# A change to a kernel

A Trainium2 kernel in raw Bass. Each change is traced through the code before it is run; then its result is given, and at the end why.

## The inputs

From the reference program:

~~~python
D_MODEL = 1024
BATCH = 1
SEQ = 512
DEPTH = 2
GRID_W = 64
CTX_LEN = 256
EPS = 1e-6
F_GROUPS = 4
F_GROUP_DIM = D_MODEL // 16
F_WIDTH = F_GROUPS * F_GROUP_DIM
M_HEADS = 4
M_HEAD_DIM = 3 * D_MODEL // 32
M_WIDTH = M_HEADS * M_HEAD_DIM
M_CHUNK = 64
K_CONV = 5
A_HEADS = 4
A_NOPE = 64
A_ROPE = 32
A_V = 3 * D_MODEL // 32
A_WIDTH = A_HEADS * A_V
Q_LORA = D_MODEL // 4
KV_LORA = D_MODEL // 8
Q_BLOCK = 128
ROPE_THETA = 10000.0
MLP_HIDDEN = 4 * D_MODEL
IN_WIDTHS = (F_WIDTH, M_WIDTH, M_WIDTH, M_WIDTH, M_WIDTH, 4 * M_HEADS, Q_LORA, KV_LORA, A_ROPE)
IN_WIDTH = F_WIDTH + 4 * M_WIDTH + 4 * M_HEADS + Q_LORA + KV_LORA + A_ROPE
MIX_WIDTH = F_WIDTH + M_WIDTH + A_WIDTH
N_META = 16
MIX_WIDTH_2 = D_MODEL
FOX_WIDTH = MIX_WIDTH_2 // 2
RET_WIDTH = MIX_WIDTH_2 - FOX_WIDTH
FOX_HEAD_DIM = 64
FOX_HEADS = FOX_WIDTH // FOX_HEAD_DIM
RET_HEADS = 4
RET_HEAD_DIM = RET_WIDTH // RET_HEADS
D_FF = -(-8 * D_MODEL // (3 * 256)) * 256
BLOCK_Q = 128
RET_CHUNK = 128
def setup_inputs(seed=0):
    out = dict(first_inputs(seed))
    for name, value in second_inputs(seed + 1).items():
        if name != "x":
            out[name + "_2"] = value
    return out
def setup_inputs(seed=0):
    import zlib
    import numpy as np
    out = dict(_drawn_inputs(seed))
    spreads = {}
    factors = {'g_norm1': 7.477,
     'g_norm2': 2.779,
     'g_mlstm': 8.0,
     'g_q_norm': 8.0,
     'g_kv_norm': 8.0,
     'ret_gn_2': 4.704,
     'ffn_norm_2': 2.848}
    for name, (base, spread) in spreads.items():
        noise = np.random.default_rng([zlib.crc32(name.encode()), seed]).standard_normal(out[name].shape)
        drawn = base * np.exp(spread * noise) if base else spread * noise
        out[name] = __import__('jax').numpy.asarray(drawn.astype(out[name].dtype))
    for name, factor in factors.items():
        out[name] = (out[name] * factor).astype(out[name].dtype)
    return out
~~~

## The kernel

This version passes the check below. Parts that the changes do not touch are left out, as marked.

~~~python
from contextlib import ExitStack, contextmanager
import numpy as np
import concourse.bass as bass
from concourse import mybir
F32 = mybir.dt.float32
F32R = mybir.dt.float32r
ALU = mybir.AluOpType
ACT = mybir.ActivationFunctionType
AX = mybir.AxisListType
P = 128
D = 1024
KT = D // P
# ... lines 13 to 77 left out
        self.sem, self.base = sem, 0
    def at(self, n):
        return self.base + n
# ... lines 81 to 252 left out
        self.arena, self.at = tensor, start
# ... lines 254 to 264 left out
class Modulation:
# ... lines 266 to 312 left out
    def finish(self, dve):
        core, v, l = self.core, self.core.nc.vector, self.l
        step = Steps(dve, self.steps)
        b0, b1 = self.first, self.first + self.count - self.lead
        dve.wait_ge(core.mod_done, 2 * (self.base + self.count))
        b = core.param[:, P_BMOD + l * MOD_BLOCKS + b0:P_BMOD + l * MOD_BLOCKS + b1]
        mod = core.mod[:].rearrange("p s k c -> p (s k) c")[:, b0:b1, :]
        step(v.tensor_tensor(mod, core.mod_sum[:, b0 + self.lead:b1 + self.lead, :], b[:, :, None].to_broadcast([P, b1 - b0, 2]), ALU.add))
        for n, (g, scale) in enumerate(((P_G1, 1), (P_G2, 4))):
            if b0 <= scale * KT < b1:
                gn = core.param[:, g + l * KT:g + (l + 1) * KT]
                step(v.scalar_tensor_tensor(core.gain[:, n, :, :], core.mod[:, scale, :, :], 1.0,
                                            gn[:, :, None].to_broadcast([P, KT, 2]), ALU.add, ALU.mult))
        self.n = step.n
# ... lines 327 to 341 left out
def setup(core):
# ... lines 343 to 346 left out
    with core.space("mod_ring", [P, MOD_RING * BLOCK]) as ring, core.space("silu_rows", [P, 4, D]) as rows, \
            core.space("sq", [P, 2, ALL]) as tmp:
        mod = Modulation(core, 0, 0, MOD_FIRST, ring[:], rows[:])
        with nc.Block(no_gpsimd_drain=True) as block:
# ... lines 351 to 372 left out
            def _(dve):
# ... lines 374 to 383 left out
                mod.finish(dve)
# ... lines 385 to 509 left out
def out_projection(core, h, mix, tokens, gates, groups, tmp, mod=None):
# ... lines 511 to 514 left out
    with nc.Block(no_gpsimd_drain=True) as block:
# ... lines 516 to 553 left out
        def _(dve):
# ... lines 555 to 569 left out
            if mod:
                dve.wait_ge(core.free.sem, core.free.at(BUFS + OUT_BLOCKS))
                mod.finish(dve)
# ... lines 573 to 579 left out
def squared_relu_mlp(core, norm, acts, tokens, gates, groups, mods):
# ... lines 581 to 586 left out
    with ExitStack() as ctx:
# ... lines 588 to 594 left out
        with nc.Block(no_gpsimd_drain=True) as block:
# ... lines 596 to 649 left out
            def _(dve):
# ... lines 651 to 674 left out
                if mods:
                    dve.wait_ge(core.free.sem, core.free.at(BUFS + QUARTERS * per))
                    mod.finish(dve)
# ... lines 678 to 838 left out
def fourier(core, arena, acts, mix, tokens, norm, l, mod_first, mods):
# ... lines 840 to 853 left out
    with nc.Block(no_gpsimd_drain=True) as block:
# ... lines 855 to 903 left out
        def _(dve):
# ... lines 905 to 912 left out
            if mods:
                mod.all_sums(dve)
                mod.finish(dve)
# ... lines 916 to 923 left out
def latent_attention(core, arena, acts, l, mix, ctx_queries):
# ... lines 925 to 960 left out
    turned_in = core.counter("turned_probs_copied")
# ... lines 962 to 965 left out
    with nc.Block(no_gpsimd_drain=True) as block:
# ... lines 967 to 977 left out
        def _(pe):
# ... lines 979 to 1016 left out
            def scores(u):
                h, t, s0, s1 = units[u]
                if u >= 2:
                    pe.wait_ge(expd.sem, expd.at(u - 1))
                out = core.buf(u)
                for c0 in range(s0 * P, s1 * P, 512):
                    c1 = min(c0 + 512, s1 * P)
                    last = nc.tensor.matmul(out[:, c0 - s0 * P:c1 - s0 * P], qt[0:A_QK, h, t * P:(t + 1) * P],
                                            kt[0:A_QK, h, c0:c1], start=True, stop=True)
                last.then_inc(scored.sem, 1)
            def turn(u):
                h, t, s0, s1 = units[u]
                pe.wait_ge(expd.sem, expd.at(u + 1))
                if u >= 1:
                    pe.wait_ge(turned_in.sem, turned_in.at(u))
                for s in range(s1 - s0):
                    last = nc.tensor.transpose(core.ps[:, 4 + s // 4, (s % 4) * P:(s % 4 + 1) * P],
                                               probs[:, u % 3, s * P:(s + 1) * P], core.ident(P))
                last.then_inc(turned.sem, 1)
            def weigh(u):
                h, t, s0, s1 = units[u]
                pe.wait_ge(turned_in.sem, turned_in.at(u + 1))
                if u >= 2:
                    pe.wait_ge(written.sem, written.at(u - 1))
                for s in range(s0, s1):
                    last = nc.tensor.matmul(core.ps[:, 6 + u % 2, 0:A_V],
                                            probs_t[:, u % 2, (s - s0) * P:(s - s0 + 1) * P],
                                            v[:, s, h * A_V:(h + 1) * A_V], start=s == s0, stop=s == s1 - 1)
                last.then_inc(summed_v.sem, 1)
            scores(0)
            for u in range(len(units)):
                if u + 1 < len(units):
                    scores(u + 1)
                if u:
                    weigh(u - 1)
                turn(u)
            weigh(len(units) - 1)
# ... lines 1054 to 1062 left out
        def _(act):
# ... lines 1064 to 1087 left out
            def exponents(u):
                h, t, s0, s1 = units[u]
                act.wait_ge(peak.sem, peak.at(u + 1))
                if u >= 3:
                    act.wait_ge(turned.sem, turned.at(u - 2))
                nc.scalar.activation(probs[:, u % 3, 0:(s1 - s0) * P], core.buf(u)[:, 0:(s1 - s0) * P], ACT.Exp,
                                     bias=top[:, u:u + 1], accum_out=total[:, u:u + 1]).then_inc(expd.sem, 1)
            exponents(0)
            for u, (h, t, s0, s1) in enumerate(units):
# ... lines 1097 to 1099 left out
                nc.scalar.activation(probs_t[:, u % 2, 0:(s1 - s0) * P],
                                     core.ps[:, 4:6, :].rearrange("p b n -> p (b n)")[:, 0:(s1 - s0) * P],
                                     ACT.Copy).then_inc(turned_in.sem, 1)
                if u + 1 < len(units):
                    exponents(u + 1)
# ... lines 1105 to 1110 left out
        def _(dve):
# ... lines 1112 to 1153 left out
            def finish(u):
                h, t, s0, s1 = units[u]
                dve.wait_ge(summed_v.sem, summed_v.at(u + 1))
                nc.vector.tensor_scalar(y[:, t, h * A_V:(h + 1) * A_V], core.ps[:, 6 + u % 2, 0:A_V],
                                        inv[:, u:u + 1], None, ALU.mult).then_inc(written.sem, 1)
            peak_of(0)
            for u in range(len(units)):
# ... lines 1161 to 1163 left out
                if u:
                    finish(u - 1)
                dve.wait_ge(expd.sem, expd.at(u + 1))
                step(nc.vector.reciprocal(inv[:, u:u + 1], total[:, u:u + 1]))
            finish(len(units) - 1)
# ... lines 1169 to 1171 left out
    for s, k in ((tables, 48), (lora_in, 32), (rotated, 1), (squared, 3), (summed, 2), (root, 2), (normed, 2), (qk_psum, 2 * A_HEADS + TT),
                 (qk_copied, 2 * A_HEADS + TT), (scored, n), (peak, n), (expd, n), (turned, n), (turned_in, n),
# ... lines 1174 to 1191 left out
def mlstm_inputs(core, arena, acts, l, m, acc):
# ... lines 1193 to 1204 left out
    turned_in = core.counter("values_copied")
# ... lines 1206 to 1209 left out
    act_chain, exponents = core.counter("gate_act_steps"), core.counter("gate_exponents")
# ... lines 1211 to 1215 left out
    with nc.Block(no_gpsimd_drain=True) as block:
# ... lines 1217 to 1224 left out
        def _(pe):
            def turn(n):
                pe.wait_ge(core.free.sem, core.free.at(BUFS + heads2 + n + 2))
                if n:
                    pe.wait_ge(turned_in.sem, turned_in.at(n))
                for t in range(TT):
                    last = nc.tensor.transpose(out_t[:, t * P:(t + 1) * P], flat[:, n % 2, t * P:(t + 1) * P],
                                               core.ident(P))
                last.then_inc(turned.sem, 1)
            for j in range(MLSTM_BLOCKS):
# ... lines 1235 to 1237 left out
                if j > heads2 + 1:
                    turn(j - heads2 - 2)
            turn(turns - 1)
            pe.wait_ge(turned_in.sem, turned_in.at(turns))
# ... lines 1242 to 1251 left out
        def _(act):
# ... lines 1253 to 1290 left out
            act.wait_ge(exponents.sem, exponents.at(1))
# ... lines 1292 to 1294 left out
        def _(dve):
# ... lines 1296 to 1339 left out
            def gates_end():
# ... lines 1341 to 1346 left out
                v.tensor_scalar(m.top, m.peak, -1.0, None, ALU.mult).then_inc(exponents.sem, 1)
# ... lines 1348 to 1364 left out
            for n in range(turns):
# ... lines 1366 to 1373 left out
                if n >= 3:
                    c = (n - 3) * P
                    nc.vector.tensor_copy(m.out_gate[:, :, c:c + P], by_t).then_inc(turned_in.sem, 1)
# ... lines 1377 to 1383 left out
                last.then_inc(turned_in.sem, 1)
# ... lines 1385 to 1397 left out
    exponents.close(1)
# ... lines 1399 to 1402 left out
    turned_in.close(turns)
    k_turned.close(TT)
def mlstm(core, arena, scratch, m, mix, ctx_out):
# ... lines 1406 to 1446 left out
    with nc.Block(no_gpsimd_drain=True) as block:
# ... lines 1448 to 1465 left out
        def _(pe):
# ... lines 1467 to 1475 left out
            def weigh(u):
                d, i, t = steps_all[u]
                n = n_out(u)
                if n >= 2:
                    pe.wait_ge(w_exp.sem, w_exp.at(n - 1))
                mask = core.const[:, C_UPPER:C_UPPER + P] if d == 0 else core.const[:, C_LOWER:C_LOWER + P]
                nc.tensor.matmul(core.ps[:, n % 2, :], core.ident(P), mask[:, None, :].to_broadcast([P, M_HEADS, P]),
                                 start=True, stop=False)
                for h in range(M_HEADS):
                    last = nc.tensor.matmul(core.ps[:, n % 2, h * P:(h + 1) * P], select[0:ROWS, d * M_HEADS + h, :],
                                            tile(m.top, t), start=False, stop=h == M_HEADS - 1)
                last.then_inc(weights_p.sem, 1)
                if n >= 2:
                    pe.wait_ge(scored.sem, scored.at(n - 1))
                for h in range(M_HEADS):
                    last = nc.tensor.matmul(core.ps[:, 2 + n % 2, h * P:(h + 1) * P], tile(m.k[0:M_DIM, h, :], t),
                                            tile(m.q[0:M_DIM, h, :], t), start=True, stop=True)
                last.then_inc(scores_p.sem, 1)
# ... lines 1494 to 1522 left out
            weigh(outs[0])
            for u in range(len(steps_all)):
                n = n_out(u)
                if u in outs and n + 1 < len(outs):
                    weigh(outs[n + 1])
# ... lines 1528 to 1658 left out
FOX_SLOT, FOX_LAST = 5, 18
# ... lines 1660 to 1662 left out
SCORE_SLOTS, SUM_SLOTS = (19, 21, 24, 28), (20, 22, 25, 29)
# ... lines 1664 to 1670 left out
def hybrid_mixers(core, arena, acts, norm, l, h_hi, h_lo):
# ... lines 1672 to 1677 left out
    reuse = Alloc(qk_ring.rearrange("p r n -> p (r n)"))
    y_ret, score = reuse(LT + 1, RET_HEADS * RET_DIM), reuse(LT + 1, SEQ2)
    y_fox = a(LT + 1, FOX_HEADS * FOX_DIM)
    flat = a(2, SEQ2)
    norm.tmp = flat
    fv = a(LT + 1, FOX_HEADS * FOX_DIM)
    probs = a(3, 2 * (2 * P + META))
    early = Alloc(probs.rearrange("p r n -> p (r n)"))
    lf, tmp = (early(1, SEQ2)[0:FOX_HEADS, 0, :] for _ in range(2))
    c_row = a(1, SEQ2)[0:FOX_HEADS, 0, :]
    probs_t = a(2, 6 * P)
    top, total, inv = (a(1, (LT + 1) * FOX_HEADS)[:, 0, :] for _ in range(3))
    qk = a(2 * RET_HEADS, SEQ2)
    cos, sin = a(1, SEQ2)[:, 0, :], a(1, SEQ2)[:, 0, :]
    decay = a(RET_HEADS, SEQ2)
    rv, gate = a(LT + 1, 2, RET_DIM), a(LT + 1, 2, RET_DIM)
    work = a(2, SEQ2)
    sig = a(1, SEQ2)[:, 0, :]
    gain = a(1, RET_HEADS)[:, 0, :]
    mean, var = a(RET_HEADS, LT + 1), a(RET_HEADS, LT + 1)
    sq_buf = work.rearrange("p a b -> p (a b)")[:, 0:(LT + 1) * RET_DIM].rearrange("p (t n) -> p t n", t=LT + 1)
    half = RET_DIM // 2
    ret_scale, fox_scale = float(RET_DIM) ** -0.5, float(FOX_DIM) ** -0.5
    real_keys = lambda t: (t + 1) * P if t < LT else 0
    units = []
    for p in range(MIX_HEADS):
        for t in (0, 1):
            units.append(((2 * p, 2 * p + 1), t))
        for t in (2, 3):
            units += [((2 * p,), t), ((2 * p + 1,), t)]
        units.append(((2 * p, 2 * p + 1), LT))
    n_units = len(units)
    per_pair = n_units // MIX_HEADS
    rows = lambda u: TOKEN_TILES[units[u][1]][1]
    real = lambda u: real_keys(units[u][1])
    heads_of = lambda u: enumerate(units[u][0])
    size = lambda u: len(units[u][0])
    column = lambda u: sum(len(hs) for hs, _ in units[:u])
    columns = lambda ap, u: ap[0:rows(u), column(u):column(u) + size(u)]
    slot_unit = lambda j, s: 2 * (j - FOX_SLOT) + s
    is_unit = lambda u: 0 <= u < n_units
    pairs = [(LT, 0, LAT, META), (LT, LAT, META, 0)] + [(s, s * P, LAT - s * P, 0) for s in range(LT)]
    ret_part = lambda j: divmod(j - RET_FIRST, 4) if j >= RET_FIRST else (None, None)
    fox_part = lambda j: divmod(j - 1, 3) if 1 <= j < RET_FIRST else (None, None)
    is_v = lambda j: fox_part(j)[1] == 2
    is_rv, is_gate = (lambda j: ret_part(j)[1] == 2), (lambda j: ret_part(j)[1] == 3)
# ... lines 1724 to 1730 stand in the diff
    scored, peak, expd = core.counter("scores_ready"), core.counter("row_max_ready"), core.counter("probs_ready")
    turned, turned_in = core.counter("probs_turned"), core.counter("turned_probs_copied")
    summed_v, written = core.counter("attention_ready"), core.counter("attention_written")
    summed_c = core.counter("c_ready")
    block_turned, block_copied = core.counter("values_turned"), core.counter("values_copied")
    tables, rotated = core.counter("tables_in"), core.counter("ret_rotated")
    gate_in, scores_p = core.counter("ret_gate_in"), core.counter("ret_scores")
    weighted, summed = core.counter("ret_weighted"), core.counter("ret_sums")
    copied, moment, root = core.counter("ret_copied"), core.counter("ret_variance"), core.counter("ret_root")
    ready, tail = core.counter("ret_ready"), core.counter("ret_tail_cleared")
    y_turned, y_copied, hi_done = core.counter("y_turned"), core.counter("y_copied"), core.counter("y_hi_ready")
    score_ps = core.ps[:, 4:6, :].rearrange("p b n -> p (b n)")
    area = core.ps[:, 6:8, :].rearrange("p b n -> p (b n)")
    sums_at = 6 * P
    with nc.Block(no_gpsimd_drain=True) as block:
        @block.sync
        def _(sp):
            core.feed(sp, MIX_BLOCKS)
        @block.gpsimd
        def _(pool):
            pool.dma_start(cos, dram["ret_cos"]).then_inc(tables.sem, 16)
            pool.dma_start(sin, dram["ret_sin"]).then_inc(tables.sem, 16)
            pool.dma_start(decay, dram["ret_decay"]).then_inc(tables.sem, 16)
            for h in range(RET_HEADS):
                pool.dma_start(gain[:, h:h + 1], dram["ret_gn"][l, 0, h * P:(h + 1) * P][:, None]).then_inc(tables.sem, 16)
            pool.wait_ge(core.added.sem, core.added.at(0))
            pool.memset(fq[FOX_DIM:FOX_DIM + 1, :, :, :], 1.0).then_inc(ones_in.sem, 1)
            pool.wait_ge(ones_in.sem, ones_in.at(1))
            pool.memset(gate[:, LT, :, :], 0.0).then_inc(tail.sem, 1)
            pool.wait_ge(summed_c.sem, summed_c.at(1))
            for h in range(FOX_HEADS):
                p, e = divmod(h, 2)
                if p >= RING_PAIRS:
                    pool.wait_ge(expd.sem, expd.at((p - RING_PAIRS + 1) * per_pair))
                pool.dma_start(fk[FOX_DIM:FOX_DIM + 1, p % RING_PAIRS, e, :], c_row[h:h + 1, :]).then_inc(
                    (c_in if p < RING_PAIRS else c_late).sem, 16)
            pool.wait_ge(written.sem, written.at(n_units))
            pool.memset(y_ret[:, LT, :], 0.0).then_inc(tail.sem, 1)
        @block.tensor
        def _(pe):
            norm.on_pe(pe)
            free = lambda j: pe.wait_ge(core.free.sem, core.free.at(j + 1))
            def area_free(units_done, blocks_done, sums_done):
                if units_done:
                    pe.wait_ge(written.sem, written.at(units_done))
                if blocks_done:
                    pe.wait_ge(block_copied.sem, block_copied.at(blocks_done))
                if sums_done:
                    pe.wait_ge(copied.sem, copied.at(sums_done))
            def scores(u):
                c, n = TOKEN_TILES[units[u][1]]
                if u >= 1:
                    pe.wait_ge(expd.sem, expd.at(u))
                r = real(u)
                mask = core.const[:, C_LOWER:C_LOWER + P]
                for e, h in heads_of(u):
                    slot = h // 2 % RING_PAIRS
                    if h // 2 < RING_PAIRS:
                        pe.wait_ge(c_in.sem, c_in.at(16 * 2 * RING_PAIRS))
                    else:
                        pe.wait_ge(c_late.sem, c_late.at(16 * (FOX_HEADS - 2 * RING_PAIRS)))
                    out, qs = score_ps[:, e * 512:], fq[0:FOX_DIM + 1, slot, h % 2, c:c + n]
                    ks = fk[0:FOX_DIM + 1, slot, h % 2, :]
                    if r:
                        nc.tensor.matmul(out[:, 0:r], qs, ks[:, 0:r], start=True, stop=False)
                        nc.tensor.matmul(out[:, r - P:r], core.ident(P), mask, start=False, stop=True)
                    last = nc.tensor.matmul(out[0:n, r:r + META], qs, ks[:, LAT:SEQ2], start=True, stop=r > 0)
                    if not r:
                        last = nc.tensor.matmul(out[0:n, 0:META], core.ident(META), mask[0:META, 0:META], start=False,
                                                stop=True)
                last.then_inc(scored.sem, 1)
            def turn(u, blocks_done):
                n, r = rows(u), real(u)
                pe.wait_ge(expd.sem, expd.at(u + 1))
                area_free(u, blocks_done, 0)
                for e, _ in heads_of(u):
                    p0, a0 = e * (r + META), e * (r + P)
                    for s in range(r // P):
                        nc.tensor.transpose(area[:, a0 + s * P:a0 + (s + 1) * P],
                                            probs[:, u % 3, p0 + s * P:p0 + (s + 1) * P], core.ident(P))
# ... lines 1811 to 1819 stand in the diff
                    for s in range(r // P):
                        nc.tensor.matmul(out, probs_t[:, u % 2, a0 + s * P:a0 + (s + 1) * P], fv[:, s, hc],
                                         start=s == 0, stop=False)
                    last = nc.tensor.matmul(out, probs_t[0:META, u % 2, a0 + r:a0 + r + n], fv[0:META, LT, hc],
                                            start=r == 0, stop=True)
                last.then_inc(summed_v.sem, 1)
# ... lines 1826 to 1832 stand in the diff
                n = h * len(pairs) + i
                c, kr = TOKEN_TILES[s]
                if n >= 2:
                    pe.wait_ge(weighted.sem, weighted.at(n - 1))
                if i == 0:
                    pe.wait_ge(rotated.sem, rotated.at(2 * h + 2))
                    pe.wait_ge(expd.sem, expd.at(n_units))
                nc.tensor.matmul(core.ps[0:kr, 4 + n % 2, 0:nq], qk[:, 2 * h + 1, c:c + kr],
                                 qk[:, 2 * h, q0:q0 + nq], start=True, stop=True).then_inc(scores_p.sem, 1)
            def ret_sums(h, blocks_done):
                pe.wait_ge(weighted.sem, weighted.at((h + 1) * len(pairs)))
                area_free(n_units, blocks_done, h)
                for t, (c, tr) in enumerate(TOKEN_TILES):
                    keys = [LT] + (list(range(t + 1)) if t < LT else [])
                    for i, s in enumerate(keys):
                        kr = TOKEN_TILES[s][1]
                        last = nc.tensor.matmul(area[0:tr, t * P:(t + 1) * P], score[0:kr, s, c:c + tr],
                                                rv[0:kr, s, h % 2, :], start=i == 0, stop=i == len(keys) - 1)
                last.then_inc(summed.sem, 1)
            product_pair(core, pe, 0, 0, UNROLL, KT, acts, SEQ2, free, norm.wait_tile(pe))
            pe.wait_ge(ones_in.sem, ones_in.at(1))
            for j in range(2, MIX_BLOCKS):
                w = core.arrived(pe, 0, j)
                free(j)
                blocks_done = sum(b < j - 1 for b in to_turn)
# ... lines 1858 to 1876 stand in the diff
            turn_block(MIX_BLOCKS - 1, RET_HEADS)
            pe.wait_ge(core.free.sem, core.free.at(BUFS + MIX_BLOCKS))
            for b, y in enumerate((y_fox, y_ret)):
                if b:
                    pe.wait_ge(ready.sem, ready.at(RET_HEADS))
                for t, (c, tr) in enumerate(TOKEN_TILES):
                    n = b * (LT + 1) + t
                    if n >= 4:
                        pe.wait_ge(y_copied.sem, y_copied.at(n - 3))
                    for i in range(4):
                        last = nc.tensor.transpose(core.ps[:, n % 4, i * P:i * P + tr], y[0:tr, t, i * P:(i + 1) * P],
                                                   core.ident(tr))
                    last.then_inc(y_turned.sem, 1)
        @block.scalar
        def _(act):
            norm.on_act(act)
            step = Steps(act, act_chain)
            def forget_gates():
                bias = core.param[0:FOX_HEADS, P_BF + l:P_BF + l + 1]
                g = core.buf(0)[0:FOX_HEADS, :]
                step(nc.scalar.activation(like_psum(lf, SEQ2), in_psum(g, SEQ2), ACT.Identity, bias=bias))
                nc.scalar.activation(like_psum(tmp, SEQ2), in_psum(g, SEQ2), ACT.Abs, bias=bias).then_inc(core.free.sem, 1)
                act.wait_ge(core.free.sem, core.free.at(BUFS + 1))
                step(nc.scalar.activation(tmp, tmp, ACT.Exp, scale=-1.0))
                step(nc.scalar.activation(tmp, tmp, ACT.Ln, bias=core.ones[0:FOX_HEADS, 0:1]))
            def evacuate(j):
                if j in rotates:
                    return
                core.computed(act, 0, j)
                if by_dve(j - 1):
                    act.wait_ge(core.free.sem, core.free.at(BUFS + j))
                p, part = fox_part(j)
                if part in (0, 1):
                    dst = (fq, fk)[part]
                    for e in range(2):
                        last = nc.scalar.activation(like_psum(dst[0:FOX_DIM, p % RING_PAIRS, e, :], SEQ2),
                                                    in_psum(core.buf(j)[e * FOX_DIM:(e + 1) * FOX_DIM, :], SEQ2),
                                                    ACT.Copy, scale=(fox_scale, 1.0)[part])
                    last.then_inc(core.free.sem, 1)
                elif is_v(j) or is_rv(j):
                    n = to_turn.index(j)
                    if n >= 2:
                        act.wait_ge(block_turned.sem, block_turned.at(n - 1))
                    nc.scalar.activation(like_psum(flat[:, n % 2, :], SEQ2), in_psum(core.buf(j), SEQ2),
                                         ACT.Copy).then_inc(core.free.sem, 1)
                elif is_gate(j):
                    h = ret_part(j)[0]
# ... lines 1924 to 1927 left out
            def exponents(u):
                n, w = rows(u), real(u) + META
                act.wait_ge(peak.sem, peak.at(u + 1))
                if u >= 3:
                    act.wait_ge(turned.sem, turned.at(u - 2))
                for e, _ in heads_of(u):
                    c = column(u) + e
                    last = nc.scalar.activation(probs[0:n, u % 3, e * w:(e + 1) * w], score_ps[0:n, e * 512:e * 512 + w],
                                                ACT.Exp, bias=top[0:n, c:c + 1], accum_out=total[0:n, c:c + 1])
                last.then_inc(expd.sem, 1)
            def copy_probs(u):
                n, r = rows(u), real(u)
                act.wait_ge(turned.sem, turned.at(u + 1))
                if u >= 2:
                    act.wait_ge(summed_v.sem, summed_v.at(u - 1))
                width = size(u) * (r + P)
                by_head = lambda ap: ap[:, 0:width].rearrange("p (e n) -> p e n", e=size(u))
                dst = probs_t[:, u % 2, :]
                if r:
                    nc.scalar.activation(by_head(dst)[:, :, 0:r], by_head(area)[:, :, 0:r], ACT.Copy)
                nc.scalar.activation(by_head(dst[0:META, :])[:, :, r:r + n], by_head(area[0:META, :])[:, :, r:r + n],
                                     ACT.Copy).then_inc(turned_in.sem, 1)
            def copy_sums(h):
                act.wait_ge(summed.sem, summed.at(h + 1))
                act.wait_ge(tail.sem, tail.at(2))
                token_major_copies(lambda o, i: nc.scalar.activation(o, i, ACT.Copy), area,
                                   y_ret[:, :, h * RET_DIM:(h + 1) * RET_DIM]).then_inc(copied.sem, 1)
            def roots(h):
                act.wait_ge(moment.sem, moment.at(h + 1))
                nc.scalar.activation(var[:, h, :], var[:, h, :], ACT.Sqrt, bias=core.eps[:, 0:1],
                                     scale=1.0 / RET_DIM).then_inc(root.sem, 1)
            def copy_hi(n):
                b, t = divmod(n, LT + 1)
                c, tr = TOKEN_TILES[t]
                act.wait_ge(y_turned.sem, y_turned.at(n + 1))
                nc.scalar.activation(h_hi[:, 4 * b:4 * b + 4, c:c + tr],
                                     core.ps[:, n % 4, :].rearrange("p (i n) -> p i n", i=4)[:, :, 0:tr],
                                     ACT.Copy).then_inc(hi_done.sem, 1)
            for j in range(1, MIX_BLOCKS + 1):
                u = slot_unit(j, 0)
                if is_unit(u):
                    exponents(u)
                if j == 1:
                    core.part_hi(act, 0, j + 1)
                    core.computed(act, 0, 0)
                    forget_gates()
# ... lines 1974 to 1984 stand in the diff
                        roots(SUM_SLOTS.index(j))
            for n in range(2 * (LT + 1)):
                copy_hi(n)
                if n == 2:
                    roots(RET_HEADS - 1)
        @block.vector
        def _(dve):
            v = nc.vector
            norm.on_dve(dve, norm.tmp)
            step = Steps(dve, chain)
            bc = lambda ap: ap[:, :, None].to_broadcast([P, LT + 1, RET_DIM])
            lo, hi = slice(0, half), slice(half, RET_DIM)
            def forget_sums():
                dve.wait_ge(act_chain.sem, act_chain.at(3))
                step(v.scalar_tensor_tensor(lf, lf, 0.0, tmp, ALU.min, ALU.subtract))
                meta, reals = slice(LAT, SEQ2), slice(0, LAT)
                step(v.tensor_tensor_scan(tmp[:, meta], lf[:, meta], lf[:, meta], 0.0, ALU.add, ALU.bypass))
                step(v.tensor_tensor_scan(tmp[:, reals], lf[:, reals], lf[:, reals], tmp[:, SEQ2 - 1:SEQ2], ALU.add,
                                          ALU.bypass))
                v.tensor_scalar(c_row, tmp, -1.0, None, ALU.mult).then_inc(summed_c.sem, 1)
            def peak_of(u):
                n, w = rows(u), real(u) + META
                dve.wait_ge(scored.sem, scored.at(u + 1))
                src = score_ps[0:n, 0:w]
                if size(u) == 2:
                    src = score_ps[0:n, :].rearrange("p (e n) -> p e n", e=2)[:, :, 0:w]
                v.tensor_reduce(columns(top, u), src, AX.X, ALU.max, negate=True).then_inc(peak.sem, 1)
            def finish(u):
                n, t, c = rows(u), units[u][1], column(u)
                dve.wait_ge(summed_v.sem, summed_v.at(u + 1))
                for e, h in heads_of(u):
                    last = v.tensor_scalar(y_fox[0:n, t, h * FOX_DIM:(h + 1) * FOX_DIM],
                                           area[0:n, sums_at + e * FOX_DIM:sums_at + (e + 1) * FOX_DIM],
                                           inv[0:n, c + e:c + e + 1], None, ALU.mult)
                last.then_inc(written.sem, 1)
            def invert(u):
                dve.wait_ge(expd.sem, expd.at(u + 1))
                step(v.reciprocal(columns(inv, u), columns(total, u)))
            def rotate(j):
                n = rotates.index(j)
                core.computed(dve, 0, j)
                if n == 0:
                    dve.wait_ge(tables.sem, tables.at(16 * (3 + RET_HEADS)))
                    dve.wait_ge(core.free.sem, core.free.at(BUFS + j))
                pv = lambda r: in_psum(core.buf(j)[r, :], SEQ2)
                step(v.tensor_tensor(like_psum(work[:, 0, :], SEQ2), pv(slice(0, P)), like_psum(cos, SEQ2), ALU.mult))
# ... lines 2031 to 2037 left out
            def gate_flat(j):
                h, n = ret_part(j)[0], to_turn.index(j)
                dve.wait_ge(gate_in.sem, gate_in.at(h + 1))
                dve.wait_ge(core.free.sem, core.free.at(BUFS + j))
                dve.wait_ge(block_turned.sem, block_turned.at(n - 1))
                v.scalar_tensor_tensor(like_psum(flat[:, n % 2, :], SEQ2), in_psum(core.buf(j), SEQ2), gain[:, h:h + 1],
                                       like_psum(sig, SEQ2), ALU.mult, ALU.mult).then_inc(core.free.sem, 1)
            def copy_block(j):
                n = to_turn.index(j)
                dve.wait_ge(block_turned.sem, block_turned.at(n + 1))
                if is_v(j):
                    p = fox_part(j)[0]
                    dst = fv[:, :, p * P:(p + 1) * P]
                else:
                    h = ret_part(j)[0]
                    dst = (rv if is_rv(j) else gate)[:, :, h % 2, :]
                    if is_rv(j) and h >= 2:
                        dve.wait_ge(summed.sem, summed.at(h - 1))
                    if is_gate(j) and h == 0:
                        dve.wait_ge(tail.sem, tail.at(1))
                token_major_copies(v.tensor_copy, area, dst).then_inc(block_copied.sem, 1)
                dve.wait_ge(block_copied.sem, block_copied.at(n + 1))
            def weight_scores(h):
                if h:
                    dve.wait_ge(summed.sem, summed.at(h))
                for i, (s, q0, nq, c) in enumerate(pairs):
                    n, kr = h * len(pairs) + i, TOKEN_TILES[s][1]
                    dve.wait_ge(scores_p.sem, scores_p.at(n + 1))
                    v.scalar_tensor_tensor(score[0:kr, s, q0:q0 + nq], core.ps[0:kr, 4 + n % 2, 0:nq], ret_scale,
                                           decay[0:kr, h, c:c + nq], ALU.mult, ALU.mult).then_inc(weighted.sem, 1)
            def group_norm(h):
                o = y_ret[:, :, h * RET_DIM:(h + 1) * RET_DIM]
                dve.wait_ge(copied.sem, copied.at(h + 1))
                step(v.tensor_reduce(mean[:, h, :], o, AX.X, ALU.add))
                step(v.tensor_scalar(mean[:, h, :], mean[:, h, :], 1.0 / RET_DIM, None, ALU.mult))
                step(v.tensor_tensor(o, o, bc(mean[:, h, :]), ALU.subtract))
                step(v.tensor_tensor(sq_buf, o, o, ALU.mult))
                v.tensor_reduce(var[:, h, :], sq_buf, AX.X, ALU.add).then_inc(moment.sem, 1)
                step(v.tensor_tensor(o, o, gate[:, :, h % 2, :], ALU.mult))
                dve.wait_ge(root.sem, root.at(h + 1))
                step(v.reciprocal(var[:, h, :], var[:, h, :]))
                v.tensor_tensor(o, o, bc(var[:, h, :]), ALU.mult).then_inc(ready.sem, 1)
                dve.wait_ge(ready.sem, ready.at(h + 1))
            def rest(n):
                b, t = divmod(n, LT + 1)
                c, tr = TOKEN_TILES[t]
                dve.wait_ge(hi_done.sem, hi_done.at(n + 1))
                v.tensor_tensor(h_lo[:, 4 * b:4 * b + 4, c:c + tr],
                                core.ps[:, n % 4, :].rearrange("p (i n) -> p i n", i=4)[:, :, 0:tr],
# ... lines 2087 to 2097 stand in the diff
                    forget_sums()
                if j - 1 in rotates:
# ... lines 2100 to 2109 stand in the diff
                    copy_block(j - 1)
                if is_unit(u + 1):
                    invert(u + 1)
                if j in SUM_SLOTS:
                    group_norm(SUM_SLOTS.index(j))
            for n in range(2 * (LT + 1)):
                rest(n)
            chain.close(step.n)
    core.close(MIX_BLOCKS, MIX_BLOCKS)
    norm.close()
    n_turn, n_pairs = len(to_turn), RET_HEADS * len(pairs)
    for s in (scored, peak, expd, turned, turned_in, summed_v, written):
        s.close(n_units)
    for s, k in ((act_chain, 3), (c_in, 16 * 2 * RING_PAIRS), (c_late, 16 * (FOX_HEADS - 2 * RING_PAIRS)), (ones_in, 1), (summed_c, 1),
                 (block_turned, n_turn), (block_copied, n_turn), (tables, 16 * (3 + RET_HEADS)), (rotated, len(rotates)),
                 (gate_in, RET_HEADS), (scores_p, n_pairs), (weighted, n_pairs), (summed, RET_HEADS),
                 (copied, RET_HEADS), (moment, RET_HEADS), (root, RET_HEADS), (ready, RET_HEADS), (tail, 2),
                 (y_turned, 2 * (LT + 1)), (y_copied, 2 * (LT + 1)), (hi_done, 2 * (LT + 1))):
        s.close(k)
def load_meta(core):
    nc = core.nc
    meta = core.counter("meta_in")
    sq = Squares(core, SEQ2)
    with core.space("sq", [P, 2, ALL]) as tmp:
        with nc.Block(no_gpsimd_drain=True) as block:
            @block.sync
            def _(sp):
                sp.dma_start(core.x[:, :, LAT:SEQ2], core.dram["meta"]).then_inc(meta.sem, 16)
            @block.scalar
            def _(act):
                act.wait_ge(meta.sem, meta.at(16))
                for m in range(KT):
                    sq.square(act, tmp, m)
            @block.gpsimd
            def _(pool):
                for m in range(KT):
                    sq.add(pool, tmp, m)
    sq.close(KT)
    meta.close(16)
def store(core, result):
    stored = core.counter("result_stored")
    with core.nc.Block(no_gpsimd_drain=True) as block:
        @block.sync
        def _(sp):
            sp.dma_start(core.dram["out"], result[:, :, 0:LAT]).then_inc(stored.sem, 16)
            sp.wait_ge(stored.sem, 16)
def build(nc, dram, stop=None):
    with ExitStack() as ctx:
        core = Core(nc, ctx, dram)
# ... lines 2159 to 2382 left out
~~~

## The check

Each version is built for the chip and then run in the instruction-level simulator with its race detector on. The run must end, and the outputs must be finite and agree with the reference within bounds. A version can fail by a data race, a semaphore race, a deadlock, NaN or inf, wrong values, a read of memory that it has not written, or a refusal by the build. The simulator fills memory that was never written with NaN and refuses most reads of bytes that still belong to an earlier tile.

## Change 1, to the kernel above

~~~diff
--- before.py
+++ after.py
@@ -1724,7 +1724,8 @@
     to_turn = [j for j in range(MIX_BLOCKS) if is_v(j) or is_rv(j) or is_gate(j)]
     rotates = [j for j in range(MIX_BLOCKS) if ret_part(j)[1] in (0, 1)]
     by_dve = lambda j: j in rotates or is_gate(j)
-    weighed_by = lambda j, s: min(max(slot_unit(j, s), 0), n_units)
+    turned_by = lambda j: min(max(slot_unit(j, 1), 0), n_units)
+    weighed_by = lambda j: min(max(slot_unit(j, 1) - 1, 0), n_units)
     chain, act_chain = core.counter("mix_steps"), core.counter("mix_act_steps")
     c_in, c_late = core.counter("c_in_keys"), core.counter("c_in_late_keys")
     ones_in = core.counter("fox_ones_in")
@@ -1811,9 +1812,10 @@
                     last = nc.tensor.transpose(area[0:META, a0 + r:a0 + r + n], probs[0:n, u % 3, p0 + r:p0 + r + META],
                                                core.ident(n))
                 last.then_inc(turned.sem, 1)
-            def weigh(u):
+            def weigh(u, blocks_done):
                 n, r = rows(u), real(u)
                 pe.wait_ge(turned_in.sem, turned_in.at(u + 1))
+                area_free(0, blocks_done, 0)
                 for e, h in heads_of(u):
                     out = area[0:n, sums_at + e * FOX_DIM:sums_at + (e + 1) * FOX_DIM]
                     hc, a0 = slice(h * FOX_DIM, (h + 1) * FOX_DIM), e * (r + P)
@@ -1826,7 +1828,9 @@
             def turn_block(j, sums_done):
                 n = to_turn.index(j)
                 pe.wait_ge(core.free.sem, core.free.at(BUFS + j + 1))
-                area_free(weighed_by(j + 1, 1), n, sums_done)
+                if turned_by(j + 1):
+                    pe.wait_ge(turned_in.sem, turned_in.at(turned_by(j + 1)))
+                area_free(weighed_by(j + 1), n, sums_done)
                 turn_tokens(core, flat[:, n % 2, :], area).then_inc(block_turned.sem, 1)
             def ret_score(h, i):
                 s, q0, nq, _ = pairs[i]
@@ -1858,19 +1862,20 @@
                 for k in range(KT):
                     s = k // 4
                     u = slot_unit(j, s)
-                    if k % 4 == 0 and is_unit(u):
-                        scores(u)
+                    if k % 4 == 0:
+                        if is_unit(u - 2):
+                            weigh(u - 2, blocks_done)
+                        if is_unit(u):
+                            scores(u)
+                        if is_unit(u - 1):
+                            turn(u - 1, blocks_done)
                     last = tile_product(nc, core.buf(j), w, k, KT, acts, SEQ2)
                     if k == KT - 1:
                         last.then_inc(core.done, 1)
-                    if k % 4 == 0 and is_unit(u - 1):
-                        weigh(u - 1)
                     if k == 1 and j in SUM_SLOTS:
                         ret_sums(SUM_SLOTS.index(j), blocks_done)
                     if k == 5 and j - 1 in to_turn:
                         turn_block(j - 1, sum(b <= j for b in SUM_SLOTS))
-                    if k % 4 == 3 and is_unit(u):
-                        turn(u, blocks_done + (s == 1 and j - 1 in to_turn))
                     if k < len(pairs) and j in SCORE_SLOTS:
                         ret_score(SCORE_SLOTS.index(j), k)
             ret_sums(RET_HEADS - 1, len(to_turn) - 1)
@@ -1974,11 +1979,12 @@
                 else:
                     evacuate(j - 1)
                     core.part_hi(act, 0, j + 1)
+                if is_unit(u - 1):
+                    copy_probs(u - 1)
+                if is_unit(u + 1):
+                    exponents(u + 1)
                 if is_unit(u):
                     copy_probs(u)
-                if is_unit(u + 1):
-                    exponents(u + 1)
-                    copy_probs(u + 1)
                 if j in SUM_SLOTS:
                     copy_sums(SUM_SLOTS.index(j))
                     if j < MIX_BLOCKS:
@@ -2087,11 +2093,10 @@
                                 h_hi[:, 4 * b:4 * b + 4, c:c + tr], ALU.subtract).then_inc(y_copied.sem, 1)
             for j in range(1, MIX_BLOCKS + 1):
                 u = slot_unit(j, 0)
+                if is_unit(u - 2):
+                    finish(u - 2)
                 if is_unit(u):
                     peak_of(u)
-                if is_unit(u - 1):
-                    finish(u - 1)
-                if is_unit(u):
                     invert(u)
                 core.part_lo(dve, 0, j + 1)
                 if j == 1:
@@ -2100,10 +2105,10 @@
                     rotate(j - 1)
                 if is_gate(j - 1):
                     gate_flat(j - 1)
+                if is_unit(u - 1):
+                    finish(u - 1)
                 if is_unit(u + 1):
                     peak_of(u + 1)
-                if is_unit(u):
-                    finish(u)
                 if j in SCORE_SLOTS:
                     weight_scores(SCORE_SLOTS.index(j))
                 if j - 1 in to_turn:
~~~

### Trace

1. The hunks, in order.
 - `weighed_by` becomes one less than the slot-1 unit; `turned_by` is new (plain Python, clamped to 0..n_units).
 - `weigh` takes `blocks_done` and waits on `block_copied`; it writes `area` columns 768 onward (bank 7).
 - `turn_block` waits on `turned_in` and on a smaller `written` count; it writes `area` (banks 6 and 7).
 - PE slot: at k%4==0 the order is weigh(u-2), scores(u), turn(u-1). The former weigh(u-1) after the product and turn(u) at k%4==3 go.
 - ACT: copy_probs(u0-1), exponents(u0+1), copy_probs(u0), where u0 = slot_unit(j, 0).
 - DVE: finish(u0-2) first, peak_of(u0), invert(u0); later finish(u0-1), peak_of(u0+1).

2. Sizes. `SEQ` 512 gives four real token tiles, so LT is 4, and `FOX_HEADS` is 8. The `units` loop gives 2 + 4 + 1 = 7 per head pair. Four pairs hold eight heads, hence n_units = 28. That agrees with `FOX_SLOT, FOX_LAST = 5, 18`: slot_unit(5,0) = 0 and slot_unit(18,1) = 27. `pairs` has 2 + 4 = 6 entries.

3. First trips. In j=5, s=0 the PE issues only scores(0); s=1 issues scores(1) and turn(0). ACT runs exponents(0), evacuation, exponents(1), copy_probs(0). DVE runs peak_of(0), invert(0), later peak_of(1). Does copy_probs(0) behind exponents(1) stall? scores(1) waits expd.at(1), which exponents(0) gives, and peak_of(1) needs only scores(1). No cycle.

4. Middle trip, j=10, u0=10. PE s=0: weigh(8) waits turned_in.at(9), given by copy_probs(8) at the end of ACT trip 9. scores(10) waits expd.at(10), exponents(9). turn(9) waits written.at(9), finish(8), which DVE runs first in trip 10. PE s=1: weigh(9) waits turned_in.at(10), copy_probs(9) in ACT trip 10; turn(10) waits written.at(10), finish(9), which precedes peak_of(11) on DVE. The rotation is consistent in the steady state.

5. Is `area` safe? turn(u-1) follows weigh(u-2), which waited for copy_probs(u-2), so the previous transposes are read. It also waits for finish(u-2), so bank 7 has no DVE reader. `turn_block(j-1)` in trip j waits turned_in.at(u1) with u1 = slot_unit(j,1), so copy_probs(u1-1) is done, and written.at(u1-1), so finish(u1-2) is done. The Trainium skill's PSUM page says two engines on one bank and quadrant collide even at different columns; these waits, plus weigh's `area_free(0, blocks_done, 0)`, keep PE apart from ACT and DVE here.

6. Is `blocks_done` right without the removed `s == 1` term? At k=4 turn_block(j-1) has not been issued (it is at k=5), so blocks below j-1 are all there are. In the next trip the count includes it. Correct.

7. Buffers. `probs` slot u%3 is refilled after turned.at(u-2), and turn(u-3) was issued earlier. `probs_t` slot u%2 is refilled after summed_v.at(u-1), weigh(u-2). For copy_probs(10) that is weigh(8), PE s=0 of the same trip, which comes first. `fv` for pair 1 is first read by weigh(7) at j=9, s=0 (u=8 has u-2=6, so weigh(7) is u=9, s=1); the V block of pair 1 is j=6, and blocks_done counts all b < 8. Closed.

8. Last trips. Trip 18 has u0=26: weigh(24), scores(26), turn(25), then weigh(25), scores(27), turn(26). So trip 19, u0=28, must still do weigh(26) and turn(27) at k=0 and weigh(27) at k=4 (u=29, u-2=27). Formerly weigh(27) stood at k=0 of trip 19, since u-1=27 there.

9. Trip 19 is also the first of `SCORE_SLOTS = (19, 21, 24, 28)`. Does ret_score meet the later weigh? On PE, `if k < len(pairs) and j in SCORE_SLOTS` issues ret_score(0,k) for k = 0..5. For n=0 and 1 there is no `weighted` wait. At k=2, n=2: `if n >= 2: pe.wait_ge(weighted.sem, weighted.at(n - 1))`, so weighted.at(1) is needed.

10. Who increments `weighted`? Only `weight_scores` on DVE. In trip 19 DVE runs finish(26), part_lo, any rotate or gate_flat, then `if is_unit(u - 1): finish(u - 1)` with u-1 = 27, and only then `if j in SCORE_SLOTS: weight_scores(...)`.

11. finish(27) begins with `dve.wait_ge(summed_v.sem, summed_v.at(u + 1))`, at(28). The 28th increment of `summed_v` comes from weigh(27), which PE issues at k=4. PE stands at k=2 waiting for weighted.at(1).

12. Can anything break this cycle? The waits sit on each engine's own instruction stream, and the 27 earlier weighs give only summed_v.at(27). No other instruction in `hybrid_mixers` increments either semaphore. The overview page of the Trainium skill says each engine has its own stream and synchronizes only through semaphores, and its PSUM page says the VectorE queue is strict FIFO and that only LDWEIGHTS is pulled ahead on TensorE; neither lets weight_scores pass finish(27) nor a matmul pass the wait. ACT offers no help: copy_probs(27) follows turn(27) and completes.

13. In the old order weigh(27) at k=0 preceded ret_score, and finish(27) needed only that, so the cycle is new. Does an earlier fault come first? Steps 3 to 7 found none through trip 18. Trip 19's k=0 and k=1 proceed: scored unit 27 is consumed before ret_score reuses banks 4 and 5 through expd.at(28).

14. Weighing: one fault, certain on every schedule. The forecast is a hang in block 19, with PE waiting at the third retention score product for `weighted` and DVE waiting in finish(27) for `summed_v`.

Verdict before the run: it deadlocks (chance of passing: 3 in 100).

### Result

The version deadlocked.

~~~text
DeadlockException: Deadlock detected!
simulate(): machine quiescent with 37 timeline(s) still parked — deadlock:
  core 0 I-11567: parked on SemWait { wait: SyncWait { sync_type: semaphore, id: 107, ant_name: Some("block_lo"), wait_mode: sem_ge_imm, wait_value: Some(208), wait_reg: None }, receive_overhead_ns: 0 }
  core 0 I-11607: parked on SemWait { wait: SyncWait { sync_type: semaphore, id: 148, ant_name: Some("attention_written"), wait_mode: sem_ge_imm, wait_value: Some(68), wait_reg: None }, receive_overhead_ns: 35 }
  core 0 I-13202: parked on SemWait { wait: SyncWait { sync_type: semaphore, id: 196, ant_name: Some("ret_weighted"), wait_mode: sem_ge_imm, wait_value: Some(1), wait_reg: None }, receive_overhead_ns: 29 }
  core 0 I-14245: parked on SemWait { wait: SyncWait { sync_type: semaphore, id: 104, ant_name: Some("block_done"), wait_mode: sem_ge_imm, wait_value: Some(206), wait_reg: None }, receive_overhead_ns: 4 }
[cut]
~~~

## Trying a fix

Steps 9 to 12 found this: I-13202, parked on `ret_weighted` at 1, is the PE in `ret_score(0, 2)`; `block_lo`, `block_done` and `attention_written` waits are other instructions. Six score products at k = 2 to 7 put the third behind `weigh(27)`, keeping the new rotation.

~~~diff
--- before.py
+++ after.py
@@ -1877,6 +1877,6 @@
                     if k == 5 and j - 1 in to_turn:
                         turn_block(j - 1, sum(b <= j for b in SUM_SLOTS))
-                    if k < len(pairs) and j in SCORE_SLOTS:
-                        ret_score(SCORE_SLOTS.index(j), k)
+                    if k >= KT - len(pairs) and j in SCORE_SLOTS:
+                        ret_score(SCORE_SLOTS.index(j), k - KT + len(pairs))
             ret_sums(RET_HEADS - 1, len(to_turn) - 1)
             turn_block(MIX_BLOCKS - 1, RET_HEADS)
~~~

At k = 4 `weigh(27)` is issued before the third product, so `finish(27)` can end and `weight_scores(0)` starts. All six products are still issued, in order, and `ret_sums` still waits for them in the next slot. The last now follows the `core.done` increment and, in the score slots that have a `turn_block` (21, 24 and 28), three follow it; its waits need nothing behind `weight_scores` in that trip. The main risk is a fault hidden beyond trip 19 or in left-out ring waits. Chance of passing: 88 in 100.

The patched version passed the check.

The run confirms that no wait cycle is left and that values and races pass; the patched version was not run on a chip. The patch cures the fault with change 1 whole. It gives up the early start of the score products: the first two wait until k=2 and 3, and in all four score slots the last product follows the slot's `core.done` increment. Another remedy, not tried, would leave the products at k=0 to 5 and move `weigh(27)` ahead of the one at k=2.

## Why change 1 failed

The rule, from the code, is that each engine meets its waits in its own stream order, so an increment must not stand behind a wait that it feeds through another engine. `finish(27)` already stood ahead of `weight_scores` before the change; what protected the pair was weigh(27) at k=0, ahead of every score product.

A chip would hang too (not run): the Trainium skill's hang page names unsatisfiable semaphore waits as a cause.

The trace in hindsight. The forecast was right, and steps 9 to 11 decided it. The printed messages show the PE's wait; DVE's wait in `finish(27)` is read from the code, and the passing patch bears it out. Step 7 has a false place: "first read by weigh(7) at j=9, s=0". slot_unit(9, 0) is 8, which gives weigh(6); weigh(7) is at s=1, as its own bracket then says. The step's conclusion about `fv` stands, since block 6 is below 8. The result settles step 13's question about an earlier fault: the PE reached the third score product, and the patched version passed. Step 12's claim that ACT's copy_probs(27) completes passes through `part_hi`, whose body is left out; the cycle does not need it.

To carry over. When a software pipeline is deepened by a stage, run its drain trips by hand against the first trip of the next phase sharing those engines, and check for this cycle: a wait on one engine needs an increment that stands behind another engine's wait, and that other wait needs work that stands behind the first wait.
